# A change to a kernel

A Trainium2 kernel in Tile. Each change is traced through the code before it is run; then its result is given, and at the end why.

## The inputs

From the reference program:

~~~python
D_MODEL = 1024
BATCH = 1
SEQ = 512
DEPTH = 2
GRID_W = 64
CTX_LEN = 256
NORM_EPS = 1e-6
HEAD_DIM = 64
DIFF_HEADS = 4
DIFF_VDIM = 2 * HEAD_DIM
DIFF_WIDTH = DIFF_HEADS * DIFF_VDIM
DIFF_PROJ = 3 * DIFF_WIDTH
DIFF_SUBLN_EPS = 1e-5
Q_BLOCK = 128
ROPE_BASE = 10000.0
ROPE_AXIS_DIM = HEAD_DIM // 2
RWKV_HEADS = 8
RWKV_WIDTH = RWKV_HEADS * HEAD_DIM
DECAY_LORA = 64
ICLR_LORA = 64
GATE_LORA = 128
RWKV_PROJ = 3 * RWKV_WIDTH + DECAY_LORA + ICLR_LORA + GATE_LORA
RWKV_SPLITS = (RWKV_WIDTH, 2 * RWKV_WIDTH, 3 * RWKV_WIDTH, 3 * RWKV_WIDTH + DECAY_LORA, 3 * RWKV_WIDTH + DECAY_LORA + ICLR_LORA)
RWKV_GN_EPS = 64e-5
EVEN_PROJ = DIFF_PROJ + RWKV_PROJ
MIX_WIDTH = DIFF_WIDTH + RWKV_WIDTH
SSM_INNER = 2 * D_MODEL
SSM_HEAD_DIM = 64
SSM_HEADS = SSM_INNER // SSM_HEAD_DIM
SSM_GROUPS = 4
SSM_HEADS_PER_GROUP = SSM_HEADS // SSM_GROUPS
SSM_STATE = 128
SSM_CONV = 5
SSM_CHUNK = 128
SSM_CONV_CH = SSM_INNER + 2 * SSM_GROUPS * SSM_STATE
SSM_NORM_EPS = 1e-5
~~~

The reference program's inputs, by name, type and shape:

~~~text
x: float32 [1, 512, 1024]
c: float32 [1, 1024]
ctx: float32 [1, 256, 1024]
c_ctx: float32 [1024]
ada_w: float32 [2, 1024, 6144]
ada_b: float32 [2, 6144]
norm_mix: float32 [2, 1024]
norm_ffn: float32 [2, 1024]
ev_w_in: float32 [1, 1024, 3328]
ev_w_out: float32 [1, 1024, 1024]
diff_lambda: float32 [1, 4, 64]
diff_subln: float32 [1, 128]
rwkv_mu: float32 [1, 2, 1792]
rwkv_w0: float32 [1, 2, 512]
rwkv_w_up: float32 [1, 2, 64, 512]
rwkv_a0: float32 [1, 2, 512]
rwkv_a_up: float32 [1, 2, 64, 512]
rwkv_g_up: float32 [1, 128, 512]
rwkv_k_k: float32 [1, 512]
rwkv_k_a: float32 [1, 512]
rwkv_r_k: float32 [1, 8, 64]
rwkv_ln_w: float32 [1, 512]
rwkv_ln_b: float32 [1, 512]
ssm_w_in: float32 [1, 1024, 5184]
ssm_conv_w: float32 [1, 5, 3072]
ssm_conv_b: float32 [1, 3072]
ssm_dt_bias: float32 [1, 2, 32]
ssm_a_log: float32 [1, 2, 32]
ssm_d: float32 [1, 32]
ssm_norm_w: float32 [1, 2048]
ssm_w_out: float32 [1, 2048, 1024]
ffn_w_up: float32 [2, 1024, 5632]
ffn_conv_w: float32 [2, 3, 2816]
ffn_conv_b: float32 [2, 2816]
ffn_w_down: float32 [2, 2816, 1024]
final_norm: float32 [1024]
~~~

## The kernel

This version passes the check below. Parts that the changes do not touch are left out, as marked.

~~~python
import math
from contextlib import ExitStack
import numpy as np
import concourse.bass as bass
from concourse import mybir
F32 = mybir.dt.float32
F32R = mybir.dt.float32r
AF = mybir.ActivationFunctionType
ALU = mybir.AluOpType
AX = mybir.AxisListType
PSUM = bass.MemoryType.PSUM
DRAM = bass.MemoryType.DRAM
D = 1024
KD = 8
NCTX = 256
NLAT = 512
T = 768
EVEN = 3328
SSM_IN = 5184
HID = 2816
NH = 22
EPS = 1e-6
CDEC = math.exp(-0.5)
def param_layout():
    cols = {}
    n = 0
    for name, w in (
        ("ada_b", 96), ("norm_mix", 16), ("norm_ffn", 16), ("final_norm", 8),
        ("mu", 28), ("w0", 8), ("a0", 8), ("k_k", 4), ("k_a", 4), ("r_k", 4), ("ln_w", 4), ("ln_b", 4),
        ("subln", 1), ("lamv", 256), ("conv_w", 120), ("conv_b", 24), ("norm_w", 16), ("ffn_cw", 132),
        ("ffn_cb", 44), ("dt_bias", 1), ("a_log", 1), ("d", 16),
    ):
        cols[name] = (n, w)
        n += w
    return cols, n
PCOLS, NPAR = param_layout()
def const_layout():
    cols = {}
    n = 0
    for name, w in (("ident", 128), ("bd", 128), ("mask", 128), ("triu", 128), ("tril", 128), ("rc", 512), ("rs", 512)):
        cols[name] = (n, w)
        n += w
    return cols, n
CCOLS, NCST = const_layout()
# ... lines 45 to 47 left out
    def put(name, v):
        o, w = CCOLS[name]
        c[:, o:o + w] = v
# ... lines 51 to 66 left out
def host_layout(inp):
    f = {k: np.asarray(v) for k, v in inp.items()}
    par = np.zeros((128, NPAR), np.float32)
    def put(name, v):
        o, w = PCOLS[name]
        par[:, o:o + w] = v
    def cols(v):
        return np.ascontiguousarray(v).reshape(-1, 128).T
# ... lines 75 to 83 left out
    put("dt_bias", np.tile(f["ssm_dt_bias"].reshape(64), 2)[:, None])
    put("a_log", np.tile(f["ssm_a_log"].reshape(64), 2)[:, None])
# ... lines 86 to 97 left out
SEG_ALL = ((1, 0, NCTX), (0, NCTX, T))
SEG_LAT = ((0, 0, NLAT),)
def build(tc, a, out, dump=None, stop=None):
    nc = tc.nc
    V, S, G, PE, SY = nc.vector, nc.scalar, nc.gpsimd, nc.tensor, nc.sync
    if dump is None:
        def dump(name, ap):
            return None
    def act(o, i, func, bias=0.0, scale=1.0, **kw):
        S.activation(out=o, in_=i, func=func, bias=bias, scale=scale, **kw)
    def tt(o, x, y, op):
        V.tensor_tensor(out=o, in0=x, in1=y, op=op)
    def ts(o, x, s1, op0, s2=None, op1=None):
        if op1 is None:
            V.tensor_scalar(out=o, in0=x, scalar1=s1, scalar2=None, op0=op0)
        else:
            V.tensor_scalar(out=o, in0=x, scalar1=s1, scalar2=s2, op0=op0, op1=op1)
    def stt(o, x, s, y, op0, op1):
        V.scalar_tensor_tensor(out=o, in0=x, scalar=s, in1=y, op0=op0, op1=op1)
    def split(hi, lo, src):
        act(hi, src, AF.Copy)
        tt(lo, src, hi.bitcast(F32), ALU.subtract)
    HALF = ((0, slice(0, 64), slice(64, 128)), (1, slice(64, 128), slice(0, 64)))
    MUL, ADD, SUB, MAX, MIN = ALU.mult, ALU.add, ALU.subtract, ALU.max, ALU.min
    with ExitStack() as es:
        cp = es.enter_context(tc.tile_pool(name="cp", bufs=1))
        wp = es.enter_context(tc.tile_pool(name="wp", bufs=3))
        pd = None
        wsp = None
        dr = es.enter_context(tc.tile_pool(name="dr", bufs=1, space=DRAM))
        par = cp.tile([128, NPAR], F32, name="par")
        cst = cp.tile([128, NCST - 1024], F32, name="cst")
        SY.dma_start(out=par, in_=a["par"])
        SY.dma_start(out=cst, in_=a["cst"][:, 0:NCST - 1024])
        def P(name, i=0, n=1):
            o, w = PCOLS[name]
            return par[:, o + i:o + i + n]
        def C(name):
            o, w = CCOLS[name]
            return cst[:, o:o + w]
        ident = C("ident")
        bd = C("bd")
        small = cp.tile([128, 16], F32, name="small")
        V.memset(small[:, 0:1], 1.0)
        ones = small[:, 0:1]
        mod = cp.tile([128, 2, 48, 2], F32, name="mod")
        am = cp.tile([128, 2, 2, 8, 2], F32, name="am")
        cs = cp.tile([128, KD, 32], F32, name="cs")
        V.memset(cs, 0.0)
        ct = cp.tile([128, KD, 2], F32, name="ct")
        SY.dma_start(out=ct, in_=a["cT"])
        act(cs[:, :, 0:2], ct, AF.Silu)
        def wload(src, k, m):
            w = wp.tile([128, 8, 128], F32, tag="ws", name="ws")
            SY.dma_start(out=w[:, 0:k, 0:m], in_=src.rearrange("(k p) m -> p k m", p=128))
            return w[:, 0:k, 0:m]
        def wsplit(src, k):
            w = wload(src, k, 128)
            hi = wsp.tile([128, 8, 128], F32R, tag="wh", name="wh")[:, 0:k, :]
            lo = wsp.tile([128, 8, 128], F32R, tag="wl", name="wl")[:, 0:k, :]
            split(hi, lo, w)
            return hi, lo
        def mm3(ps, whl, xhl, k0, nk, segs, first=True, last=True, xk0=0):
            wh, wl = whl
            xh, xl = xhl
            for k in range(nk):
                for j, (w, x) in enumerate(((wh, xh), (wh, xl), (wl, xh))):
                    for po, lo, hi in segs:
                        PE.matmul(ps[:, po:po + hi - lo], lhsT=w[:, k0 + k, :], rhs=x[:, xk0 + k, lo:hi],
                                  start=(first and k == 0 and j == 0), stop=(last and k == nk - 1 and j == 2))
        DSEG = ((256, 0, NCTX), (512, NCTX, T))
        LSEG = ((512, 0, NLAT),)
        LSEG_OFF = ((512, NCTX, T),)
        def dense_ps():
            return pd.tile([128, 1024], F32, tag="d", name="dps")
        def ada(layer, blocks, pool, tag="t", bufs=1):
            for b0 in range(blocks[0], blocks[1], 4):
                ps = pool.tile([128, 512], F32, tag=tag, name="adaps", bufs=bufs)
                for g in range(4):
                    b = b0 + g
                    w = wload(a["ada_w"][layer][:, b * 128:(b + 1) * 128], KD, 128)
                    for k in range(KD):
                        PE.matmul(ps[32 * g:32 * g + 32, 0:128], lhsT=cs[:, k, :], rhs=w[:, k, :],
                                  start=(k == 0), stop=(k == KD - 1))
                ev = wp.tile([128, 128], F32, tag="adaev", name="adaev", bufs=2)
                act(ev, ps[:, 0:128], AF.Copy)
                PE.transpose(ps[:, 128:256], ev, ident)
                tt(mod[:, layer, b0:b0 + 4, :],
                   ps[:, 128:256].rearrange("p (g c) -> p g c", g=4)[:, :, 0:2],
                   P("ada_b", layer * 48 + b0, 4).unsqueeze(2).to_broadcast([128, 4, 2]), ADD)
        def prep_am(layer, which, pname):
            stt(am[:, layer, which], mod[:, layer, 8 + 24 * which:16 + 24 * which, :], 1.0,
                P(pname, layer * 8, 8).unsqueeze(2).to_broadcast([128, 8, 2]), ADD, MUL)
        def rsqrt_small(v, n):
            w = wp.tile([128, 4, 48], F32, tag="rsq", name="rsq", bufs=2)
            r, t = w[:, 0, 0:n], w[:, 1, 0:n]
            act(r, v, AF.Sqrt)
            V.reciprocal(out=r, in_=r)
            tt(t, r, r, MUL)
            tt(t, t, v, MUL)
            ts(t, t, -0.5, MUL, 1.5, ADD)
            tt(r, r, t, MUL)
            return r
        def bcast_rows(ps, off, r, nt):
            for i in range(nt):
                PE.matmul(ps[:, off + i * 128:off + (i + 1) * 128], lhsT=r[:, i:i + 1].to_broadcast([128, 128]),
                          rhs=ident, start=True, stop=True)
        def bcast_heads(ps, off, r, nt):
            for i in range(nt):
                for e in range(2):
                    PE.matmul(ps[64 * e:64 * e + 64, off + i * 128:off + (i + 1) * 128],
                              lhsT=r[:, 2 * i + e:2 * i + e + 1].to_broadcast([128, 64]), rhs=ident, start=True, stop=True)
        def norm_rows(x, sqf, n, nk, col, scale, eps, ps=None):
# ... lines 211 to 219 left out
            v = wp.tile([128, 48], F32, tag="rsv", name="rsv", bufs=2)[:, 0:nt]
# ... lines 221 to 224 left out
        def norm_mod(pool, x, h, layer, which, segs, n):
            rs = norm_rows(lambda k: x[:, k, :], lambda k: pool.tile([128, n], F32, tag="sq", name="sq", bufs=2),
                           n, KD, ones, 1.0 / D, EPS)
            hh, hl = h
            for k in range(KD):
                t = pool.tile([128, n], F32, tag="nt", name="nt", bufs=2)
                tt(t, x[:, k, :], rs, MUL)
                for c, lo, hi in segs:
                    act(t[:, lo:hi], t[:, lo:hi], AF.Identity, bias=mod[:, layer, 24 * which + k, c:c + 1],
                        scale=am[:, layer, which, k, c:c + 1])
                split(hh[:, k, :], hl[:, k, :], t)
        xspill = dr.tile([128, KD, T], F32, name="xspill")
        projd = dr.tile([4, 128, 4, T], F32, name="projd")
        attd = dr.tile([128, 4, T], F32, name="attd")
        rwd = dr.tile([128, 4, T], F32, name="rwd")
        with ExitStack() as e0:
            pr0 = e0.enter_context(tc.tile_pool(name="pr0", bufs=1))
            wa = pr0.tile([128, T], F32, name="wa")
            gs = pr0.tile([128, T], F32, name="gs")
            with ExitStack() as e1:
                pd = e1.enter_context(tc.tile_pool(name="pd", bufs=2, space=PSUM))
                wsp = e1.enter_context(tc.tile_pool(name="wsp", bufs=2))
                p0 = e1.enter_context(tc.tile_pool(name="p0", bufs=1))
                pp = e1.enter_context(tc.tile_pool(name="pp", bufs=2, space=PSUM))
                hh = p0.tile([128, KD, T], F32R, name="hh")
                hl = p0.tile([128, KD, T], F32R, name="hl")
                with tc.tile_pool(name="px", bufs=1) as px:
                    x = px.tile([128, KD, T], F32, name="x")
# ... lines 253 to 262 left out
                p0 = e1.enter_context(tc.tile_pool(name="p0b", bufs=1))
                rot = p0.tile([128, 1024], F32, name="rot")
                SY.dma_start(out=rot, in_=a["cst"][:, NCST - 1024:NCST])
                NS = ((256, 0, 512), (512, 0, 256))
                lam = p0.tile([128, 8], F32, name="lam")
                lv = p0.tile([128, 2, 64], F32, name="lv")
# ... lines 269 to 276 left out
                subw = p0.tile([128, 1], F32, name="subw")
                ts(subw, P("subln"), 1.0 - lam_init, MUL)
                def proj0(m, base):
                    ps = dense_ps()
                    w = wsplit(a["ev_w_in"][:, base + m * 128:base + (m + 1) * 128], KD)
                    mm3(ps, w, hs, 0, KD, DSEG)
                    return ps
                def rope(ps, nm):
                    o = p0.tile([128, T], F32, tag=nm, name=nm, bufs=2)
                    act(o[:, 0:NCTX], ps[:, 256:512], AF.Copy)
                    sh = p0.tile([128, NLAT], F32, tag="rsh", name="rsh", bufs=1)
                    V.stream_shuffle(sh, ps[:, 512:1024], [(i + 16) % 32 for i in range(32)])
                    tt(o[:, NCTX:T], ps[:, 512:1024], rot[:, 0:512], MUL)
                    tt(sh, sh, rot[:, 512:1024], MUL)
                    tt(o[:, NCTX:T], o[:, NCTX:T], sh, ADD)
                    return o
                def tr_evac(src_cols, hi, lo):
                    n = len(src_cols)
                    ps = pp.tile([128, 512], F32, tag="t", name="tps", bufs=1)
                    for i, sc in enumerate(src_cols):
                        PE.transpose(ps[:, i * 128:(i + 1) * 128], sc, ident)
                    v = ps[:, 0:n * 128].rearrange("p (n c) -> p n c", c=128)
                    split(hi, lo, v)
                def stack_q(qT):
                    qs = [p0.tile([128, T], F32R, tag="qs%d" % m, name="qs") for m in range(2)]
                    for m, own, oth in HALF:
                        act(qs[m][own], qT[own], AF.Copy)
                        tt(qs[m][oth], qT[own], qs[m][own].bitcast(F32), SUB)
                    return qs
                def stack_k(kT):
                    ka = [p0.tile([128, T], F32R, tag="ka%d" % m, name="ka") for m in range(2)]
                    kl = [p0.tile([128, T], F32R, tag="kl%d" % m, name="kl") for m in range(2)]
                    for m, own, oth in HALF:
                        act(ka[m][own], kT[own], AF.Copy)
                        act(ka[m][oth], kT[own], AF.Copy)
                        tt(kl[m][own], kT[own], ka[m][own].bitcast(F32), SUB)
                        act(kl[m][oth], kl[m][own].bitcast(F32), AF.Copy)
                    return ka, kl
                def softmax_units(qs, ks, q0, nq, nk, vbase, aTh, aTl):
                    ka, kl = ks
                    st = p0.tile([128, 8], F32, tag="st", name="st", bufs=2)
                    pr = p0.tile([128, 2, T], F32, tag="pr", name="pr", bufs=1)
                    s = pp.tile([128, 1536], F32, tag="s", name="s", bufs=1)
# ... lines 320 to 335 left out
                    aa = p0.tile([128, T], F32, tag="aa", name="aa", bufs=2)
# ... lines 337 to 342 left out
                def attention(h, qs, ks, vT):
                    ot = p0.tile([128, T], F32, tag="ot", name="ot", bufs=2)
                    vh = p0.tile([128, 6, 128], F32R, tag="vh", name="vh", bufs=1)
                    vl = p0.tile([128, 6, 128], F32R, tag="vl", name="vl", bufs=1)
                    for k0, k1 in ((0, 4), (4, 6)):
                        tr_evac([vT[:, kk * 128:(kk + 1) * 128] for kk in range(k0, k1)], vh[:, k0:k1, :], vl[:, k0:k1, :])
                    for q0, nqt, nk, o0 in ((0, 2, 256, 0), (256, 4, T, 256)):
                        aTh = p0.tile([128, 6, 512], F32R, tag="aTh", name="aTh", bufs=1)
                        aTl = p0.tile([128, 6, 512], F32R, tag="aTl", name="aTl", bufs=1)
                        for qq in range(nqt):
                            softmax_units(qs, ks, q0 + qq * 128, qq, nk, 0, aTh, aTl)
                        po = pp.tile([128, 512], F32, tag="t", name="tps", bufs=1)
# ... lines 355 to 360 left out
                    rs = norm_rows(lambda k: ot, lambda k: p0.tile([128, T], F32, tag="sqa", name="sqa", bufs=1),
                                   T, 1, ones, 1.0 / 128, 1e-5, ps=pp.tile([128, 1536], F32, tag="s", name="s", bufs=1)[:, 0:1024])
                    stt(ot, ot, subw, rs, MUL, MUL)
                    SY.dma_start(out=attd[:, h, :], in_=ot)
                for h in range(4):
                    ps = proj0(8 + h, 0)
                    vT = p0.tile([128, T], F32, tag="vT", name="vT", bufs=1)
# ... lines 368 to 374 left out
                muc = p0.tile([128, 14], F32, name="muc")
                tt(muc, P("mu", 0, 14), P("mu", 14, 14), ADD)
                ts(muc, muc, -1.0, MUL, 1.0, ADD)
                def tshift(j):
                    ps = proj0(j, 1536)
                    o = p0.tile([128, T], F32, tag="tsh", name="tsh", bufs=3)
                    act(o, ps[:, 256:1024], AF.Copy, scale=muc[:, j:j + 1])
                    for lo, hi in ((0, NCTX), (NCTX, T)):
                        stt(o[:, lo + 1:hi], ps[:, 256 + lo:256 + hi - 1], P("mu", j), o[:, lo + 1:hi], MUL, ADD)
                        stt(o[:, lo:hi - 1], ps[:, 256 + lo + 1:256 + hi], P("mu", 14 + j), o[:, lo:hi - 1], MUL, ADD)
                    return o
# ... lines 386 to 392 left out
                for j in (4, 5, 6, 7, 0, 1, 2, 3, 8, 9, 10, 11):
# ... lines 394 to 396 left out
                    if q == 1:
                        kr = p0.tile([128, T], F32, tag="kr", name="kr", bufs=4)
                        act(kr, o, AF.Copy, scale=P("k_k", j % 4))
                        krs.append(kr)
                    if j == 7:
                        ps = pp.tile([128, 1536], F32, tag="s", name="s", bufs=1)
                        for m, kr in enumerate(krs):
                            sq = p0.tile([128, T], F32, tag="sqa", name="sqa", bufs=1)
# ... lines 405 to 408 left out
                        v = wp.tile([128, 48], F32, tag="rsv", name="rsv", bufs=2)
                        ts(v, ps[:, 0:48], 1e-12, MAX)
                        r = rsqrt_small(v, 48)
                        for m, kr in enumerate(krs):
                            ps = pp.tile([128, 1536], F32, tag="s", name="s", bufs=1)
# ... lines 414 to 419 left out
            with ExitStack() as e2:
                pw = e2.enter_context(tc.tile_pool(name="pw", bufs=1))
                pq = e2.enter_context(tc.tile_pool(name="pq", bufs=2, space=PSUM))
                lora = pw.tile([128, 2, 512], F32, name="lora")
                SY.dma_start(out=lora, in_=a["lora"])
                gup = pw.tile([128, 512], F32, name="gup")
                SY.dma_start(out=gup, in_=a["g_up"])
                hb = pw.tile([128, 24], F32, name="hb")
# ... lines 428 to 431 left out
                bdr = pw.tile([128, 4, 128], F32, name="bdr")
                bdm = pw.tile([128, 128], F32, name="bdm")
# ... lines 434 to 436 left out
                rmask = pw.tile([128, 1024], F32, name="rmask")
                V.memset(rmask, 1.0)
                V.memset(rmask.rearrange("p (c t) -> p c t", t=64)[:, :, 0:1], 0.0)
                mask = C("mask")
                def load_slice(q, t0, nm):
                    t = pw.tile([128, 4, 256], F32, tag=nm, name=nm, bufs=1)
                    SY.dma_start(out=t, in_=projd[q, :, :, t0:t0 + 256])
                    return t
# ... lines 445 to 447 left out
                for gi in range(3):
                    chunks = {}
                    mt = pw.tile([128, 32, 64], F32, tag="mt", name="mt", bufs=1)
                    for d in range(2):
                        t0 = (gi * 256, (0, 512, 256)[gi])[d]
                        rs_, ks_, kks_ = (load_slice(q, t0, nm) for q, nm in ((0, "slr"), (1, "slk"), (3, "slkk")))
# ... lines 454 to 459 left out
                        sg = pw.tile([128, 4, 256], F32, tag="sg", name="sg", bufs=1)
                        ta = pw.tile([128, 4, 256], F32, tag="ta", name="ta", bufs=1)
                        for m2 in range(2):
                            zp = pq.tile([128, 2, 256], F32, tag="za", name="za")
                            ap_ = pq.tile([128, 2, 256], F32, tag="za", name="za")
# ... lines 465 to 476 left out
                        V.tensor_tensor_scan(out=sgf, data0=rmask, data1=sgf, initial=0.0, op0=MUL, op1=ADD)
                        wx = pw.tile([128, 4, 4, 65], F32, tag="wx", name="wx", bufs=1)
                        V.memset(wx[:, :, :, 0:1], 1.0)
                        act(wx[:, :, :, 1:65], sg.rearrange("p m (c t) -> p m c t", t=64), AF.Exp, scale=-CDEC)
                        act(sg, sg, AF.Exp, scale=CDEC)
                        kd = pw.tile([128, 4, 256], F32, tag="kd", name="kd", bufs=1)
# ... lines 483 to 488 left out
                        if t0 not in kds:
                            kds[t0] = pw.tile([128, 4, 256], F32, tag="kds", name="kds", bufs=2)
# ... lines 491 to 493 left out
                        g1 = pw.tile([128, 4, 4, 2, 64], F32, tag="g1", name="g1", bufs=1)
# ... lines 495 to 500 left out
                        if d == 1:
                            vr = pw.tile([128, 4, 256], F32, tag="vr", name="vr", bufs=1)
# ... lines 503 to 505 left out
                        for c in range(4):
# ... lines 507 to 509 left out
                            z = pw.tile([128, 4, 2, 128], F32, tag="z", name="z", bufs=8)
# ... lines 511 to 513 left out
                            wc = pw.tile([128, 4], F32, tag="wc", name="wc", bufs=8)
                            V.tensor_copy(wc, wx[:, :, c, 64])
                            ar = pw.tile([128, 4, 64], F32, tag="ar", name="ar", bufs=8)
                            gp = [pq.tile([128, 4, 128], F32, tag="g", name="g") for _ in range(2)]
# ... lines 518 to 523 left out
                            for par_, own, oth in HALF:
                                p_ = gp[par_]
                                tt(mt[own, u0:u0 + 4, :], p_[own, :, 0:64],
                                   mask[own, 0:64].unsqueeze(1).to_broadcast([64, 4, 64]), MUL)
                                tt(ar[own], p_[own, :, 64:128],
                                   mask[own, 64:128].unsqueeze(1).to_broadcast([64, 4, 64]), MUL)
                                tt(z[oth, :, par_, :], p_[oth],
                                   mask[oth].unsqueeze(1).to_broadcast([64, 4, 128]), MUL)
                            kb = pw.tile([128, 4, 128], F32, tag="kb", name="kb", bufs=8)
                            tp = pq.tile([128, 4, 128], F32, tag="g", name="g")
# ... lines 534 to 536 left out
                            vv = pw.tile([128, 4, 2, 64], F32, tag="vv", name="vv", bufs=8)
                            ck.update(z=z, wc=wc, ar=ar, kb=kb, vv=vv, t0=t0)
                            if c % 2 == 1:
                                tp = pq.tile([128, 4, 128], F32, tag="g", name="g")
                                for m in range(4):
                                    PE.transpose(tp[:, m, :], vr[:, m, c * 64 - 64:c * 64 + 64], ident)
                                for cc, rows in ((c - 1, slice(0, 64)), (c, slice(64, 128))):
                                    for par_, own, oth in HALF:
                                        act(chunks[d, cc]["vv"][oth, :, par_, :], tp[rows, :, 64 * par_:64 * par_ + 64], AF.Copy)
                    dd = pw.tile([128, 32, 32], F32, tag="dd", name="dd", bufs=1)
                    dt_ = pw.tile([128, 32, 32], F32, tag="dt", name="dt", bufs=1)
                    xt = pw.tile([128, 32, 64], F32, tag="xt", name="xt", bufs=1)
# ... lines 549 to 553 left out
                    V.memset(dd.rearrange("p t s -> p (t s)")[:, ::33], 1.0)
# ... lines 555 to 559 left out
                    x1 = pw.tile([128, 32, 32], F32, tag="x1", name="x1", bufs=1)
                    for i in range(2):
# ... lines 562 to 564 left out
                        V.memset(xt[B1[i], :, 0:32], 0.0)
                    qt = dt_
                    for st_ in range(2):
                        for u2 in range(2):
                            mp = pq.tile([128, 16, 32], F32, tag="g", name="g")
# ... lines 570 to 584 left out
                    for c in range(4):
                        for d in range(2):
# ... lines 587 to 597 left out
                            rp = pq.tile([128, 4, 64], F32, tag="c", name="c", bufs=3)
# ... lines 599 to 601 left out
                            rh = pw.tile([128, 4, 64], F32, tag="rh", name="rh", bufs=2)
                            act(rh, rp, AF.Copy)
                            yp = pq.tile([128, 4, 64], F32, tag="c", name="c", bufs=3)
# ... lines 605 to 608 left out
                            up = pq.tile([128, 4, 64], F32, tag="c", name="c", bufs=3)
# ... lines 610 to 614 left out
                            sp = pq.tile([128, 4, 64], F32, tag="c", name="c", bufs=3)
# ... lines 616 to 621 left out
                            nst = pw.tile([128, 4, 64], F32, tag="st%d" % d, name="st", bufs=2)
# ... lines 623 to 628 left out
                            if t0 not in yts:
                                yts[t0] = pw.tile([128, 4, 256], F32, tag="yt", name="yt", bufs=2)
# ... lines 631 to 638 left out
                    for t0 in ((0,), (), (256, 512))[gi]:
                        y = yts[t0]
                        kd = kds[t0]
                        rsl = load_slice(0, t0, "slr")
                        vsl = load_slice(2, t0, "slv")
                        tt(kd, kd, rsl, MUL)
                        for m2 in range(2):
                            ms = slice(2 * m2, 2 * m2 + 2)
                            ps = pq.tile([128, 2, 256], F32, tag="g", name="g")
# ... lines 648 to 650 left out
                            ps = pq.tile([128, 2, 256], F32, tag="g", name="g")
# ... lines 652 to 654 left out
                        sq = pw.tile([128, 4, 256], F32, tag="sg", name="sg", bufs=1)
                        act(sq, y, AF.Square)
                        ps = pq.tile([128, 512], F32, tag="g", name="g")
# ... lines 658 to 662 left out
                        v = wp.tile([128, 48], F32, tag="rsv", name="rsv", bufs=2)[:, 0:16]
                        ts(v, ps[:, 0:16], 1.0 / 64, MUL, 64e-5, ADD)
                        r = rsqrt_small(v, 16)
                        for m2 in range(2):
                            ms = slice(2 * m2, 2 * m2 + 2)
                            ps = pq.tile([128, 2, 256], F32, tag="g", name="g")
# ... lines 669 to 679 left out
                            ps = pq.tile([128, 2, 256], F32, tag="g", name="g")
# ... lines 681 to 694 left out
        def residual(x, ps, layer, gidx, m, segs, off):
            for c, lo, hi in segs:
                stt(x[:, m, lo:hi], ps[:, off + lo:off + hi], mod[:, layer, gidx * 8 + m, c:c + 1], x[:, m, lo:hi], MUL, ADD)
        def ffn(layer, x, segs, n, msegs, pool):
            off = 1024 - n
            hh = pool.tile([128, KD, n], F32R, name="fhh")
            hl = pool.tile([128, KD, n], F32R, name="fhl")
# ... lines 702 to 704 left out
            def upj(col):
                ps = dense_ps()
                mm3(ps, wsplit(up[:, col * 128:(col + 1) * 128], KD), (hh, hl), 0, KD, msegs)
                return ps
            for j0, j1 in ((0, 8), (8, 16), (16, 22)):
                acts = []
                for j in range(j0, j1):
                    ps = upj(NH + j)
                    t = pool.tile([128, n], F32, tag="fg", name="fg", bufs=2)
# ... lines 714 to 721 left out
                    ah = pool.tile([128, n], F32R, tag="ah", name="ah", bufs=12)
                    al = pool.tile([128, n], F32R, tag="al", name="al", bufs=12)
# ... lines 724 to 732 left out
        def load_split(pool, dst, k, src, n):
            f = pool.tile([128, n], F32, tag="lsp", name="lsp", bufs=3)
            SY.dma_start(out=f, in_=src)
            split(dst[0][:, k, :], dst[1][:, k, :], f)
        with ExitStack() as e3:
            pxr = e3.enter_context(tc.tile_pool(name="pxr", bufs=1, side="right"))
            x = pxr.tile([128, KD, T], F32, name="x0")
            SY.dma_start(out=x, in_=a["xT"])
            with ExitStack() as e:
                pd = e.enter_context(tc.tile_pool(name="pd1", bufs=3, space=PSUM))
                wsp = e.enter_context(tc.tile_pool(name="wsp1", bufs=2))
                pm = e.enter_context(tc.tile_pool(name="pm", bufs=1))
                mix = (pm.tile([128, KD, T], F32R, name="mh"), pm.tile([128, KD, T], F32R, name="ml"))
# ... lines 746 to 752 left out
            with ExitStack() as e:
                pd = e.enter_context(tc.tile_pool(name="pd2", bufs=4, space=PSUM))
                wsp = e.enter_context(tc.tile_pool(name="wsp2", bufs=2))
                pf = e.enter_context(tc.tile_pool(name="pf", bufs=1))
# ... lines 757 to 760 left out
            gyd = dr.tile([16, 128, NLAT], F32, name="gyd")
            SY.dma_start(out=xspill, in_=x)
            with ExitStack() as e:
                pd = e.enter_context(tc.tile_pool(name="pd3", bufs=2, space=PSUM))
                ps_ = e.enter_context(tc.tile_pool(name="ps3", bufs=4, space=PSUM))
                wsp = e.enter_context(tc.tile_pool(name="wsp3", bufs=2))
                ph = e.enter_context(tc.tile_pool(name="ph", bufs=1))
                h1 = (ph.tile([128, KD, T], F32R, name="h1h"), ph.tile([128, KD, T], F32R, name="h1l"))
                with tc.tile_pool(name="pn", bufs=1) as pn:
                    norm_mod(pn, x, h1, 1, 0, SEG_ALL, T)
                e3.close()
                def sps(w=512):
                    return ps_.tile([128, 512], F32, tag="s", name="sps")[:, 0:w]
                def proj1(c0, msegs):
                    ps = dense_ps()
                    mm3(ps, wsplit(a["ssm_w_in"][:, c0:c0 + 128], KD), h1, 0, KD, msegs)
                    return ps
                pm = e.enter_context(tc.tile_pool(name="pm1", bufs=1))
                ch = pm.tile([128, NLAT], F32R, name="ch")
                eh = pm.tile([128, NLAT], F32R, name="eh")
                nbt = pm.tile([128, 4, 64], F32, name="nbt")
                wdt = pm.tile([128, 6, 64], F32, name="wdt")
                dec = pm.tile([128, 4, 64], F32, name="dec")
                i2 = pm.tile([128, 64], F32R, name="i2")
                idr = pm.tile([128, 128], F32R, name="idr")
                mneg = pm.tile([128, 2, 4, 128], F32R, name="mneg")
                tt(i2, ident[:, 0:64], ident[:, 64:128], ADD)
                act(idr, ident, AF.Copy)
                BIG = 2.0 ** 100
                for d, nm in ((0, "triu"), (1, "tril")):
                    ts(mneg[:, d], C(nm).unsqueeze(1).to_broadcast([128, 4, 128]), BIG, MUL, -BIG, ADD)
                R = slice(64, 128)
                RF, RB = slice(64, 96), slice(96, 128)
                with tc.tile_pool(name="pt", bufs=1) as pt:
                    def tl(nm):
                        return pt.tile([128, T], F32, name=nm)[R]
# ... lines 797 to 819 left out
                    na = pt.tile([128, 1], F32, name="na")
# ... lines 821 to 824 left out
                    rm = pt.tile([128, T], F32, name="rm")
# ... lines 826 to 830 left out
                    cum = pt.tile([128, T], F32, name="cum")
                    daf = pt.tile([128, T], F32, name="daf")
# ... lines 833 to 837 left out
                    wtt = pt.tile([128, T], F32, name="wtt")
# ... lines 839 to 843 left out
                    ec = pt.tile([128, NLAT], F32, name="ec")
                    act(ec[R], cl, AF.Exp)
                    for dst, src in ((ch, cl), (eh, ec[R])):
                        hi_ = pt.tile([128, NLAT], F32R, tag="hi_", name="hi_", bufs=1)
# ... lines 848 to 850 left out
                    et = pt.tile([128, 4], F32, name="et")
                    act(et[RF], ec[RF, 127::128], AF.Copy)
                    act(et[RB], ec[RB, 0::128], AF.Copy)
                    dg = pt.tile([128, 4, 64], F32, name="dg")
                    onm = pt.tile([128, 128], F32, name="onm")
# ... lines 856 to 869 left out
                pm = e.enter_context(tc.tile_pool(name="pm2", bufs=1))
                def conv1(ps, ci, segs, off, o):
                    n = o.shape[-1]
                    cw = [P("conv_w", i * 24 + ci) for i in range(5)]
                    act(o, ps[:, off:1024], AF.Identity, bias=P("conv_b", ci), scale=cw[2])
                    for _, lo, hi in segs:
                        for i in (0, 1, 3, 4):
                            s_ = i - 2
                            a0, a1 = lo + max(0, -s_), hi - max(0, s_)
                            stt(o[:, a0:a1], ps[:, off + a0 + s_:off + a1 + s_], cw[i], o[:, a0:a1], MUL, ADD)
                    act(o, o, AF.Silu)
                def to_tok(dst, src, nt):
                    for i0 in range(0, nt, 4):
                        i1 = min(nt, i0 + 4)
                        ps = sps()
                        for i in range(i0, i1):
                            PE.transpose(ps[:, (i - i0) * 128:(i - i0 + 1) * 128], src[:, i * 128:(i + 1) * 128], ident)
                        act(dst[:, i0:i1, :], ps[:, 0:(i1 - i0) * 128].rearrange("p (n c) -> p n c", c=128), AF.Copy)
                for g in range(4):
                    bf = pm.tile([128, T], F32, tag="bf", name="bf")
                    conv1(proj1(4096 + g * 128, DSEG), 16 + g, SEG_ALL, 256, bf)
                    bt = pm.tile([128, 6, 128], F32, tag="bt", name="bt")
                    to_tok(bt, bf, 6)
                    cf = pm.tile([128, NLAT], F32, tag="cf", name="cf", bufs=2)
                    conv1(proj1(4608 + g * 128, LSEG_OFF), 20 + g, SEG_LAT, 512, cf)
                    cb = pm.tile([128, NLAT], F32, tag="cb", name="cb")
# ... lines 896 to 900 left out
                    xt_ = pm.tile([128, 6, 512], F32, tag="xt", name="xt", bufs=2)
                    xf = []
                    for j in range(4):
                        o = pm.tile([128, T], F32, tag="xf", name="xf", bufs=4)
# ... lines 905 to 908 left out
                    for j in range(4):
                        o = pm.tile([128, NLAT], F32, tag="sz", name="sz", bufs=5)
# ... lines 911 to 914 left out
                    for d in range(2):
                        hs0 = slice(d * 32 + 8 * g, d * 32 + 8 * g + 8)
                        def xw_of(tt_):
                            xw = pm.tile([128, 512], F32, tag="xw", name="xw", bufs=2)
                            tt(xw.rearrange("p (h q) -> p h q", h=8), xt_[:, tt_, :].rearrange("p (h q) -> p h q", h=8),
                               wdt[:, tt_, hs0].unsqueeze(2).to_broadcast([128, 8, 64]), MUL)
                            return xw
# ... lines 922 to 925 left out
                        hc = pm.tile([128, 512], F32, tag="hst", name="hst", bufs=9)
                        act(hc, ps, AF.Copy)
                        hst[d][order[0]] = hc
                        for n_ in range(3):
# ... lines 930 to 932 left out
                            hn = pm.tile([128, 512], F32, tag="hst", name="hst", bufs=9)
# ... lines 934 to 939 left out
                    for j in range(4):
                        yb = ps_.tile([128, 512], F32, tag="y", name="y", bufs=1) if False else None
                        mms = []
                        for e_ in range(2):
                            hd = 8 * g + 2 * j + e_
                            ex = []
                            for d in range(2):
# ... lines 947 to 950 left out
                                x_ = pm.tile([128, 512], F32, tag="ex", name="ex", bufs=3)
# ... lines 952 to 955 left out
                            m_ = pm.tile([128, 512], F32, tag="m_", name="m_", bufs=2)
# ... lines 957 to 959 left out
                        t1 = pm.tile([128, 512], F32, tag="t1", name="t1", bufs=2)
                        t2 = pm.tile([128, 512], F32, tag="t2", name="t2", bufs=1)
                        for d, t_ in ((0, t1), (1, t2)):
                            ix = d * 32 + 8 * g + 2 * j
                            sel = pm.tile([128, 2, 64], F32R, tag="sel", name="sel", bufs=2)
# ... lines 965 to 982 left out
                        gt = pm.tile([128, 512], F32, tag="gy", name="gy", bufs=5)
# ... lines 984 to 986 left out
                    for j in range(4):
                        sq = pm.tile([128, 512], F32, tag="t2", name="t2", bufs=1)
# ... lines 989 to 992 left out
                    v = wp.tile([128, 48], F32, tag="rsv", name="rsv", bufs=2)[:, 0:4]
# ... lines 994 to 1002 left out
        with ExitStack() as e3:
            pxr = e3.enter_context(tc.tile_pool(name="pxr1", bufs=1, side="right"))
            x = pxr.tile([128, KD, NLAT], F32, name="x1")
            SY.dma_start(out=x, in_=xspill[:, :, NCTX:T])
            with ExitStack() as e:
                pd = e.enter_context(tc.tile_pool(name="pd4", bufs=3, space=PSUM))
                wsp = e.enter_context(tc.tile_pool(name="wsp4", bufs=2))
                pm = e.enter_context(tc.tile_pool(name="pm4", bufs=1))
                mix = (pm.tile([128, 16, NLAT], F32R, name="mh1"), pm.tile([128, 16, NLAT], F32R, name="ml1"))
# ... lines 1012 to 1020 left out
            with ExitStack() as e:
                pd = e.enter_context(tc.tile_pool(name="pd5", bufs=4, space=PSUM))
                wsp = e.enter_context(tc.tile_pool(name="wsp5", bufs=2))
                pf = e.enter_context(tc.tile_pool(name="pf1", bufs=1))
                ffn(1, x, SEG_LAT, NLAT, LSEG, pf)
                rs = norm_rows(lambda k: x[:, k, :], lambda k: pf.tile([128, NLAT], F32, tag="sq", name="sq", bufs=2),
                               NLAT, KD, ones, 1.0 / D, EPS)
                for k in range(KD):
                    o = pf.tile([128, NLAT], F32, tag="nt", name="nt", bufs=2)
                    stt(o, x[:, k, :], P("final_norm", k), rs, MUL, MUL)
                    SY.dma_start(out=out[:, k, :], in_=o)
_OUT = (128, KD, NLAT)
def kernel(**inputs):
# ... lines 1034 to 1038 left out
    aps = {k[3:]: nc.dram_tensor(k, v.shape, mybir.dt.from_np(v.dtype), kind="ExternalInput").ap() for k, v in arrays.items()}
    out = nc.dram_tensor("out_0", _OUT, F32, kind="ExternalOutput").ap()
# ... lines 1041 to 1046 left out
~~~

## The check

Each version is built for the chip and then run in the instruction-level simulator with its race detector on. The run must end, and the outputs must be finite and agree with the reference within bounds. A version can fail by a data race, a semaphore race, a deadlock, NaN or inf, wrong values, a read of memory that it has not written, or a refusal by the build. The simulator fills memory that was never written with NaN and refuses most reads of bytes that still belong to an earlier tile. Tile gives a tile its slot at its first write; tiles of one tag take their slots in the order in which the code first writes them, while other ready work may be reordered; a deadlock over slots is found when the kernel is built. The race detector takes semaphore waits and drains, with what follows from them, as order. Queue order serves between TensorE's matmuls and transposes, except in the row-tile case below; on another engine it does not order a compute instruction's write after an earlier compute instruction's read, whatever the distance. It also counts as data races, when nothing orders them, two engines on one PSUM bank and 32-partition quadrant, reads included; two matmuls from different row tiles of one tiling mode into one bank and quadrant; and two Pool instructions in which different Q7 cores both read or both write the same 16 partitions, the cores being counted from each operand's start partition. A wait on an engine's compute instruction covers its earlier compute instructions. Most reads of SBUF or PSUM bytes last written under another tensor's name are refused, padding included.

## Change 1, to the kernel above

~~~diff
--- before.py
+++ after.py
@@ -5,6 +5,7 @@
 from concourse import mybir
 F32 = mybir.dt.float32
 F32R = mybir.dt.float32r
+BF16 = mybir.dt.bfloat16
 AF = mybir.ActivationFunctionType
 ALU = mybir.AluOpType
 AX = mybir.AxisListType
@@ -121,7 +122,7 @@
     MUL, ADD, SUB, MAX, MIN = ALU.mult, ALU.add, ALU.subtract, ALU.max, ALU.min
     with ExitStack() as es:
         cp = es.enter_context(tc.tile_pool(name="cp", bufs=1))
-        wp = es.enter_context(tc.tile_pool(name="wp", bufs=3))
+        wp = es.enter_context(tc.tile_pool(name="wp", bufs=2))
         pd = None
         wsp = None
         dr = es.enter_context(tc.tile_pool(name="dr", bufs=1, space=DRAM))
@@ -173,12 +174,14 @@
         def ada(layer, blocks, pool, tag="t", bufs=1):
             for b0 in range(blocks[0], blocks[1], 4):
                 ps = pool.tile([128, 512], F32, tag=tag, name="adaps", bufs=bufs)
-                for g in range(4):
-                    b = b0 + g
-                    w = wload(a["ada_w"][layer][:, b * 128:(b + 1) * 128], KD, 128)
-                    for k in range(KD):
-                        PE.matmul(ps[32 * g:32 * g + 32, 0:128], lhsT=cs[:, k, :], rhs=w[:, k, :],
-                                  start=(k == 0), stop=(k == KD - 1))
+                src = a["ada_w"][layer][:, b0 * 128:(b0 + 4) * 128].rearrange("(k p) m -> p k m", p=128)
+                for k0 in range(0, KD, 2):
+                    w = wp.tile([128, 2, 512], F32, tag="ws", name="aws")
+                    SY.dma_start(out=w, in_=src[:, k0:k0 + 2, :])
+                    for k in range(2):
+                        for g in range(4):
+                            PE.matmul(ps[32 * g:32 * g + 32, 0:128], lhsT=cs[:, k0 + k, :], rhs=w[:, k, g * 128:(g + 1) * 128],
+                                      start=(k0 + k == 0), stop=(k0 + k == KD - 1))
                 ev = wp.tile([128, 128], F32, tag="adaev", name="adaev", bufs=2)
                 act(ev, ps[:, 0:128], AF.Copy)
                 PE.transpose(ps[:, 128:256], ev, ident)
@@ -395,7 +398,7 @@
                     o = tshift(j)
                     SY.dma_start(out=projd[q, :, j % 4, :], in_=o)
                     if q == 1:
-                        kr = p0.tile([128, T], F32, tag="kr", name="kr", bufs=4)
+                        kr = p0.tile([128, T], F32, tag="qT" if j < 6 else "kT", name="kr", bufs=2)
                         act(kr, o, AF.Copy, scale=P("k_k", j % 4))
                         krs.append(kr)
                     if j == 7:
@@ -434,12 +437,12 @@
                 ts(bdm, bd, 1.0 / 64, MUL)
                 for m in range(4):
                     ts(bdr[:, m, :], bd, P("r_k", m), MUL)
-                rmask = pw.tile([128, 1024], F32, name="rmask")
+                rmask = pw.tile([128, 256], F32, name="rmask")
                 V.memset(rmask, 1.0)
-                V.memset(rmask.rearrange("p (c t) -> p c t", t=64)[:, :, 0:1], 0.0)
+                V.memset(rmask[:, ::64], 0.0)
                 mask = C("mask")
-                def load_slice(q, t0, nm):
-                    t = pw.tile([128, 4, 256], F32, tag=nm, name=nm, bufs=1)
+                def load_slice(q, t0, nm, bufs=1):
+                    t = pw.tile([128, 4, 256], F32, tag=nm, name=nm, bufs=bufs)
                     SY.dma_start(out=t, in_=projd[q, :, :, t0:t0 + 256])
                     return t
                 state = [None, None]
@@ -448,9 +451,10 @@
                 for gi in range(3):
                     chunks = {}
                     mt = pw.tile([128, 32, 64], F32, tag="mt", name="mt", bufs=1)
+                    pre = {}
                     for d in range(2):
                         t0 = (gi * 256, (0, 512, 256)[gi])[d]
-                        rs_, ks_, kks_ = (load_slice(q, t0, nm) for q, nm in ((0, "slr"), (1, "slk"), (3, "slkk")))
+                        rs_, ks_, kks_ = (load_slice(q, t0, nm, b) for q, nm, b in ((0, "slr", 2), (1, "slk", 1), (3, "slkk", 2)))
                         if d == 1:
                             rv, kv, kkv = (x[:, :, ::-1] for x in (rs_, ks_, kks_))
                             wv = wa[:, t0:t0 + 256][:, ::-1]
@@ -474,9 +478,10 @@
                                 act(ta[:, m, :], ap_[:, mm, :], AF.Tanh, bias=hb[:, 8 + 4 * d + m:9 + 4 * d + m], scale=0.5)
                         sgf = sg.rearrange("p m t -> p (m t)")
                         ts(sgf, sgf, 0.5, MUL, 0.5, ADD)
-                        V.tensor_tensor_scan(out=sgf, data0=rmask, data1=sgf, initial=0.0, op0=MUL, op1=ADD)
-                        wx = pw.tile([128, 4, 4, 65], F32, tag="wx", name="wx", bufs=1)
-                        V.memset(wx[:, :, :, 0:1], 1.0)
+                        for m in range(4):
+                            V.tensor_tensor_scan(out=sg[:, m, :], data0=rmask, data1=sg[:, m, :], initial=0.0, op0=MUL, op1=ADD)
+                        wx = pw.tile([128, 4, 4, 65], F32, tag="wx", name="wx", bufs=2)
+                        G.memset(wx[:, :, :, 0:1], 1.0)
                         act(wx[:, :, :, 1:65], sg.rearrange("p m (c t) -> p m c t", t=64), AF.Exp, scale=-CDEC)
                         act(sg, sg, AF.Exp, scale=CDEC)
                         kd = pw.tile([128, 4, 256], F32, tag="kd", name="kd", bufs=1)
@@ -491,7 +496,7 @@
                             V.tensor_copy(kds[t0], kdn)
                         else:
                             tt(kds[t0], kds[t0], kdn, ADD)
-                        g1 = pw.tile([128, 4, 4, 2, 64], F32, tag="g1", name="g1", bufs=1)
+                        g1 = pw.tile([128, 4, 4, 2, 64], F32, tag="g1", name="g1", bufs=2)
                         for par_, own, oth in HALF:
                             for src, slot in ((ta, par_), (kd, 1 - par_)):
                                 tt(g1[own, :, :, slot, :].rearrange("p m c t -> p (m c) t"),
@@ -503,7 +508,10 @@
                             act(vr, vs_[:, :, ::-1], AF.Copy)
                         else:
                             vr = vs_
-                        for c in range(4):
+                        pre[d] = (t0, rv, kkv, wx, g1, vr)
+                    for c in range(4):
+                        for d in range(2):
+                            t0, rv, kkv, wx, g1, vr = pre[d]
                             ck = {}
                             chunks[d, c] = ck
                             cs_ = slice(c * 64, c * 64 + 64)
@@ -523,12 +531,13 @@
                             u0 = d * 16 + c * 4
                             for par_, own, oth in HALF:
                                 p_ = gp[par_]
-                                tt(mt[own, u0:u0 + 4, :], p_[own, :, 0:64],
-                                   mask[own, 0:64].unsqueeze(1).to_broadcast([64, 4, 64]), MUL)
+                                act(mt[own, u0:u0 + 4, :], p_[own, :, 0:64], AF.Copy)
+                                act(z[oth, :, par_, :], p_[oth], AF.Copy)
                                 tt(ar[own], p_[own, :, 64:128],
                                    mask[own, 64:128].unsqueeze(1).to_broadcast([64, 4, 64]), MUL)
-                                tt(z[oth, :, par_, :], p_[oth],
-                                   mask[oth].unsqueeze(1).to_broadcast([64, 4, 128]), MUL)
+                                zz = z[oth, :, par_, :].rearrange("p m (k t) -> p m k t", k=2)
+                                G.affine_select(out=zz, in_=zz, pattern=[[0, 4], [1, 2], [1, 64]], compare_op=ALU.is_ge,
+                                                fill=0.0, base=-1, channel_multiplier=-1)
                             kb = pw.tile([128, 4, 128], F32, tag="kb", name="kb", bufs=8)
                             tp = pq.tile([128, 4, 128], F32, tag="g", name="g")
                             for m in range(4):
@@ -543,26 +552,28 @@
                                 for cc, rows in ((c - 1, slice(0, 64)), (c, slice(64, 128))):
                                     for par_, own, oth in HALF:
                                         act(chunks[d, cc]["vv"][oth, :, par_, :], tp[rows, :, 64 * par_:64 * par_ + 64], AF.Copy)
-                    dd = pw.tile([128, 32, 32], F32, tag="dd", name="dd", bufs=1)
-                    dt_ = pw.tile([128, 32, 32], F32, tag="dt", name="dt", bufs=1)
+                    dd = pw.tile([128, 32, 32], F32, tag="sg", name="dd", bufs=1)
+                    dt_ = pw.tile([128, 32, 32], F32, tag="ta", name="dt", bufs=1)
                     xt = pw.tile([128, 32, 64], F32, tag="xt", name="xt", bufs=1)
                     B0 = (slice(0, 32), slice(64, 96))
                     B1 = (slice(32, 64), slice(96, 128))
                     for i in range(2):
                         V.transpose(out=dd[B0[i]], in_=mt[B0[i], :, 0:32].rearrange("p u t -> p t u"))
                         V.transpose(out=dd[B1[i]], in_=mt[B1[i], :, 32:64].rearrange("p u t -> p t u"))
+                    G.affine_select(out=dd, in_=dd, pattern=[[1, 32], [-1, 32]], compare_op=ALU.is_ge, fill=0.0, base=-1,
+                                    channel_multiplier=0)
                     V.memset(dd.rearrange("p t s -> p (t s)")[:, ::33], 1.0)
                     for k in range(1, 31):
                         n = 31 - k
                         tt(dt_[:, 0:n, 0:k], dd[:, k + 1:32, k:k + 1].to_broadcast([128, n, k]),
                            dd[:, k:k + 1, 0:k].to_broadcast([128, n, k]), MUL)
                         tt(dd[:, k + 1:32, 0:k], dd[:, k + 1:32, 0:k], dt_[:, 0:n, 0:k], ADD)
-                    x1 = pw.tile([128, 32, 32], F32, tag="x1", name="x1", bufs=1)
+                    x1 = pw.tile([128, 32, 32], F32, tag="kd", name="x1", bufs=1)
                     for i in range(2):
                         V.transpose(out=xt[B0[i], :, 0:32].rearrange("p u t -> p t u"), in_=dd[B0[i]])
                         V.transpose(out=xt[B1[i], :, 32:64].rearrange("p u t -> p t u"), in_=dd[B1[i]])
                         V.transpose(out=x1[B0[i]].rearrange("p u s -> p s u"), in_=dd[B0[i]].rearrange("p t s -> p s t"))
-                        V.memset(xt[B1[i], :, 0:32], 0.0)
+                        G.memset(xt[B1[i], :, 0:32], 0.0)
                     qt = dt_
                     for st_ in range(2):
                         for u2 in range(2):
@@ -599,7 +610,7 @@
                             for m in range(4):
                                 for par_, own, oth in HALF:
                                     PE.matmul(rp[own, m, :], lhsT=z[:, m, par_, 0:64], rhs=vv[:, m, par_, :], start=True, stop=True)
-                            rh = pw.tile([128, 4, 64], F32, tag="rh", name="rh", bufs=2)
+                            rh = pw.tile([128, 4, 64], F32, tag="rh", name="rh", bufs=1)
                             act(rh, rp, AF.Copy)
                             yp = pq.tile([128, 4, 64], F32, tag="c", name="c", bufs=3)
                             for m in range(4):
@@ -639,7 +650,7 @@
                     for t0 in ((0,), (), (256, 512))[gi]:
                         y = yts[t0]
                         kd = kds[t0]
-                        rsl = load_slice(0, t0, "slr")
+                        rsl = load_slice(0, t0, "slr", 2)
                         vsl = load_slice(2, t0, "slv")
                         tt(kd, kd, rsl, MUL)
                         for m2 in range(2):
~~~

### Trace

1. Hunks in order.
- `BF16` is added as a name; no printed line uses it.
- `wp` goes from 3 to 2 buffers by default, which affects tag "ws".
- `ada` loads `[128, 2, 512]` tiles under "ws", with `k` outside `g`, into four quadrants of one bank.
- `kr` moves from its own tag with 4 slots to tags "qT" (j 4, 5) and "kT" (j 6, 7) with 2 each.
- `rmask` is 256 wide, and the scan runs once per `m`.
- `load_slice` takes `bufs`, default 1. "slr" and "slkk" get 2, "slk" gets 1.
- `wx` and `g1` get 2 slots; the memset of `wx` moves to Pool.
- Preparation for both `d` is now finished into `pre[d]`, and then chunks run with `c` outside and `d` inside.
- `mt` and `z` are evacuated by ScalarE copies; `z` is masked by a Pool `affine_select`.
- `dd`, `dt_`, `x1` share tags "sg", "ta", "kd". `dd` is masked by Pool, and the `xt` memset moves to Pool. `rh` has 1 slot.
- The final `rsl` load passes 2.

2. "ws" in `ada`. A tile is 2*512*4 = 4096 bytes, equal to 8*128*4. For b0, `k0` is 0, 2, 4, 6, each trip taking one tile, released after 8 matmuls. No trip holds two tiles while asking for a third, and `wsplit` holds one. Two slots rotate freely.

3. Do the interleaved groups in `ps` clear each other? Group g writes partitions 32g to 32g+31, columns 0:128. `start` is true only at k0+k = 0 and `stop` only at 7. The Trainium skill's PSUM page puts a first matmul's clear over the bank times the written quadrants, so groups in different quadrants stay independent. The columns g*128 of the load match block b0+g. All use K = 128, one row tile, so queue order serves. This closes.

4. `kr`. Live tiles are j = 4, 5 in "qT" and 6, 7 in "kT", two each, all kept in `krs`. Both tags hold exactly two. Each is written whole by `act(kr, o, ...)` before its reads. The earlier users of those tags are in omitted lines; `rope` allocates `[128, T]` with `bufs=2`, the same size. No conflict shows.

5. Scan. The old scan covered 1024 columns with zeros in `rmask` each 64. The new one covers 256 with zeros at 0, 64, 128, 192 from `rmask[:, ::64]`, for m = 0..3. Column 0 of each `m` resets either way. The values are the same.

6. Which tiles from preparation survive into the chunk loop? `pre[d] = (t0, rv, kkv, wx, g1, vr)`.
- `rv` is a view of "slr", two slots: d = 0 and d = 1 fit.
- `kkv` is a view of "slkk", two slots: fit.
- `wx`, `g1`: two slots: fit.
- `ks_` is not carried; its slot frees after preparation.
- `vr` for d = 1 is tag "vr", one tile per group: fit.
- `vr` for d = 0 is `vs_` itself, by `vr = vs_`.

7. So which slot does `vs_` hold? Its assignment is in an omitted line between the `g1` block and `if d == 1:`, outside every hunk, so unchanged. The printed facts: `load_slice` has default `bufs=1`, `q = 2` is the value slice, and the final pass uses `load_slice(2, t0, "slv")` with no count. The final `rsl` call had to be given 2 to match its shared tag, while `vsl` was left alone. The unchanged assignment through `load_slice` therefore leaves one slot, with "slv" the evident tag; the exact tag text cannot be read.

8. Follow that slot for gi = 0.
- d = 0: DMA at t0 = 0 first-writes slv(0). `vr = vs_`.
- d = 1: DMA at t0 = 512 would first-write slv(1). With one slot it needs slv(0) released.
- `act(vr, vs_[:, :, ::-1], AF.Copy)` reads slv(1), so vr(1) waits on that DMA.
- slv(0) is released only after all its accessors. Those include `PE.transpose(tp[:, m, :], vr[:, m, c * 64 - 64:c * 64 + 64], ident)` at (c=1, d=0) and at (c=3, d=0).

Formerly the d = 0 chunks all came before the d = 1 load, so slv(0) was finished first.

9. Could reordering rescue it by running the (c=3, d=0) transposes early? Their `tp` is a "g" tile of `pq`. "g" tiles are first written in code order: (0,0) gp, gp, tp; (0,1) gp, gp, tp; (1,0) gp, gp, tp, then tp from `vr`; (1,1) gp, gp, tp, then tp from vr(1); then c = 2, and c = 3. The last "g" tile of (1,1) is first written by a transpose reading vr(1). That needs slv(1), which needs the slot of slv(0), which needs the (3,0) transpose, whose "g" tile follows the (1,1) one. The chain closes on itself. The first trips through (1,0) can proceed, since `g1`, `rv`, `kkv` and `wx` of d = 1 do not need `vs_`; the stop is at (1,1). No priority choice breaks a fixed order within "g".

10. New tags. `dd` under "sg" is 32*32*4 = 4096 bytes, equal to 4*256*4. It comes after both sg tiles, which are consumed in preparation. `dt_` after "ta" and `x1` after "kd" are likewise not in `pre`. No second cycle is visible there.

11. Pool select on `z`. The operand is SBUF, so Pool may touch it; the PSUM read stays with ScalarE. The condition is k + t - p - 1 >= 0: strict t > p for k = 0, t >= p for k = 1. The mask constants' contents are in omitted `shape_constants`, so equality cannot be proved. For `dd` the condition t - s >= 1 keeps strictly lower entries and the diagonal is then set to 1. Whether off-block reads of unmasked `mt` matter rests on omitted lines.

12. Pool memsets of `wx` and `xt` target SBUF and write the same bytes under the same tile; Tile supplies waits. `rh` with one slot is written and then read in each trip, with no second held.

13. Space in `pw`: added 4096 (slr) + 4096 (slkk) + 4160 (wx) + 8192 (g1) = 20544. Removed 12288 (dd, dt, x1) + 1024 (rh) + 3072 (rmask) = 16384. Net is +4160, against -4096 for "ws": +64 bytes. The growth in this scope is small.

14. Weighing. The masks and space show nothing wrong. The value slice is carried across the second direction's load on a single slot, and the ordered "g" tag turns that into a cycle on every schedule. It is found while building, before any value is computed. The remaining doubt is the omitted line naming the tag of `vs_`. The forecast is a deadlock over slots.

Verdict before the run: it deadlocks (chance of passing: 14 in 100).

### Result

The version deadlocked.

~~~text
DeadlockException: Deadlock detected!
Tile slv_3315 (needed by I-3316, InstDMACopy from kernel.py::446) is waiting for a slot of tag 'slv' (without tag= or offset=, a tile's tag is its name) of pool 'pw' (bufs=1); all of that tag's slots are held by slv_3262.
Tile za_4371 (needed by I-4373, InstMatmult from kernel.py::471) is waiting for a slot of tag 'za' (without tag= or offset=, a tile's tag is its name) of pool 'pq' (bufs=2); all of that tag's slots are held by za_4361, za_4362.
Tile slk_4409 (needed by I-4410, InstDMACopy from kernel.py::446) is waiting for a slot of tag 'slk' (without tag= or offset=, a tile's tag is its name) of pool 'pw' (bufs=1); all of that tag's slots are held by slk_4355.
Tile wx_5457 (needed by I-5458, InstMemset from kernel.py::484) is waiting for a slot of tag 'wx' (without tag= or offset=, a tile's tag is its name) of pool 'pw' (bufs=2); all of that tag's slots are held by wx_4386, wx_4440.
Tile slr_5424 (needed by I-5425, InstDMACopy from kernel.py::446) is waiting for a slot of tag 'slr' (without tag= or offset=, a tile's tag is its name) of pool 'pw' (bufs=2); all of that tag's slots are held by slr_4353, slr_4407.
Tile slkk_5428 (needed by I-5429, InstDMACopy from kernel.py::446) is waiting for a slot of tag 'slkk' (without tag= or offset=, a tile's tag is its name) of pool 'pw' (bufs=2); all of that tag's slots are held by slkk_4357, slkk_4411.
Tile ws_7711 (needed by I-7712, InstDMACopy from kernel.py::153) is waiting for a slot of tag 'ws' (without tag= or offset=, a tile's tag is its name) of pool 'wp' (bufs=2); all of that tag's slots are held by ws_7597, ws_7654.
If the tiles on a line above must be live at the same time, raise bufs= for their tag or give some of them another tag.
  line 1052, in kernel: with _tile.TileContext(nc) as tc:
~~~

## Trying a fix

Steps 7 to 9 found this fault. slv_3315 is the second direction's value load, issued at line 446. slv_3262 is the first direction's slice, still held through vr = vs_ in pre[0], and tag 'slv' has bufs=1. The other printed waits likely queue behind that cycle.

~~~diff
--- before.py
+++ after.py
@@ -505,8 +505,9 @@
                         vs_ = load_slice(2, t0, "slv")
                         if d == 1:
-                            vr = pw.tile([128, 4, 256], F32, tag="vr", name="vr", bufs=1)
+                            vr = pw.tile([128, 4, 256], F32, tag="slk", name="vr", bufs=1)
                             act(vr, vs_[:, :, ::-1], AF.Copy)
                         else:
-                            vr = vs_
+                            vr = pw.tile([128, 4, 256], F32, tag="vr", name="vr", bufs=1)
+                            act(vr, vs_, AF.Copy)
                         pre[d] = (t0, rv, kkv, wx, g1, vr)
                     for c in range(4):
~~~

The first copy frees slv before the second load. The reversed copy takes slk after ks_ is consumed, so both slices live without added space. Printed tiles already total about 212640 bytes against the Trainium skill's SBUF page's 208 KiB, so a second slv slot would likely overflow. Hidden risks are the Pool selects: z at partitions 64 to 127 and dd at 0 to 127 use different Q7 cores on shared partitions, and the masks rest on omitted constants. Chance of passing: 60 in 100.

The patched version passed the check.

The pass confirms that freeing "slv" by a copy and putting the reversed slice under "slk" removes the cycle; it was not run on a chip. The patch cures the fault and keeps the interleaving. It gives up an early load: the next group's first `ks_` now waits for the last `vr` transposes, and d = 0 gains a copy. The pass reports no space total, so the claim that a second "slv" slot would likely overflow is untested.

## Why change 1 failed

The deciding rule, from the check, is that tiles of one tag are first written in code order. The "g" tile of the d = 0 transpose at c = 3 therefore cannot go ahead of the one at c = 1, d = 1. The earlier kernel finished all d = 0 chunks before the d = 1 load, so the slice was already free.

On a chip. The build stops while the instructions are being ordered, so no program exists and nothing reaches a chip.

The trace in hindsight. The forecast was right. Steps 8 and 9 decided it. Step 8 has one false detail, "d = 1: DMA at t0 = 512": for gi = 0, `(gi * 256, (0, 512, 256)[gi])[d]` gives 0, and 512 belongs to gi = 1. The cycle does not depend on it. Step 7 inferred the tag and the count from a left-out line; the message confirms both. Step 4 on the earlier "qT" and "kT" users and step 11 on the masks also rest partly on left-out lines. The build's stop did not test the masks; the patched version's pass covers both as far as the check reaches.

To carry over. When a loop is split so that tiles are carried past the other direction's loads, count slots for every carried name, following aliases such as `vr = vs_` to the tag behind them. Then check whether the last reader's own output tile is ordered behind work that needs the next load.
